# A change to a kernel

A Trainium2 kernel in Tile. Each change is traced through the code before it is run; then its result is given, and at the end why.

## The inputs

From the reference program:

~~~python
D_MODEL = 1024
BATCH = 1
SEQ = 256
DEPTH = 2
MLSTM_INNER = 2 * D_MODEL
MLSTM_HEADS = 4
MLSTM_HEAD_DIM = MLSTM_INNER // MLSTM_HEADS
MLSTM_CONV = 4
QKV_BLOCK = 4
MLSTM_CHUNK = 128
S5_GROUP = 16
S5_GROUPS = D_MODEL // S5_GROUP
S5_STATE = 64
S5_CHUNK = 128
DT_MIN = 0.001
DT_MAX = 0.1
D_FF = 2816
N_EXPERTS = 8
TOP_K = 2
N_EVEN = (DEPTH + 1) // 2
N_ODD = DEPTH // 2
DEEPNORM_ALPHA = (2 * DEPTH) ** 0.25
DEEPNORM_BETA = (8 * DEPTH) ** -0.25
LN_EPS = 1e-5
GRID_W = 64
CTX_LEN = 256
N_MIXERS = 3
EPS = 1e-6
ROPE_BASE = 10000.0
Q_BLOCK = 128
N_MOD = 6
MLA_HEADS = 8
MLA_NOPE = 128
MLA_ROPE = 64
MLA_V = 128
MLA_Q_RANK = 384
MLA_KV_RANK = 256
HG_HEADS = 8
HG_DK = D_MODEL // HG_HEADS
HG_DV = D_MODEL // HG_HEADS
HG_CHUNK = 64
DF_HEADS = 8
DF_DQK = D_MODEL // (2 * DF_HEADS)
DF_DV = 2 * DF_DQK
D_FF_2 = -(-(8 * D_MODEL) // (3 * 256)) * 256
N_MLA = (DEPTH + N_MIXERS - 1) // N_MIXERS
N_HG = (DEPTH + N_MIXERS - 2) // N_MIXERS
N_DF = DEPTH // N_MIXERS
def setup_inputs(seed=0):
    out = dict(first_inputs(seed))
    for name, value in second_inputs(seed + 1).items():
        if name != "x":
            out[name + "_2"] = value
    return out
def setup_inputs(seed=0):
    import zlib
    import numpy as np
    out = dict(_drawn_inputs(seed))
    spreads = {}
    factors = {'ada_b': 3.279,
     'ln_mix_g': 2.729,
     'ln_mix_b': 2.83,
     'ln_ffn_g': 2.924,
     'ln_ffn_b': 2.824,
     'mlstm_conv_b': 6.962,
     'mlstm_norm_w': 8.0,
     'mlstm_skip': 8.0,
     's5_lambda_re': 64.0,
     's5_lambda_im': 40.512,
     's5_b_re': 64.0,
     's5_b_im': 64.0,
     's5_c_re': 46.016,
     's5_c_im': 64.0,
     's5_log_dt': 55.424,
     's5_b_glu': 6.132,
     'norm1_w_2': 7.053,
     'norm2_w_2': 6.452,
     'mla_q_norm_w_2': 8.0,
     'mla_kv_norm_w_2': 8.0,
     'mla_qn_w_2': 8.0,
     'mla_qr_w_2': 8.0,
     'mla_kn_w_2': 8.0,
     'mla_kr_w_2': 8.0,
     'hg_o_norm_w_2': 27.082}
    for name, (base, spread) in spreads.items():
        noise = np.random.default_rng([zlib.crc32(name.encode()), seed]).standard_normal(out[name].shape)
        drawn = base * np.exp(spread * noise) if base else spread * noise
        out[name] = jnp.asarray(drawn.astype(out[name].dtype))
    for name, factor in factors.items():
        out[name] = (out[name] * factor).astype(out[name].dtype)
    return out
~~~

## The kernel

This version passes the check below. Parts that the changes do not touch are left out, as marked.

~~~python
import math
from contextlib import ExitStack
import numpy as np
import concourse.bass as bass
import concourse.tile as tile
from concourse import mybir
F32 = mybir.dt.float32
FR = mybir.dt.float32r
I32 = mybir.dt.int32
U32 = mybir.dt.uint32
AF = mybir.ActivationFunctionType
OP = mybir.AluOpType
AX = mybir.AxisListType
PSUM = bass.MemoryType.PSUM
P = 128
D = 1024
T = 256
NT = 2
KD = 8
FF = 2816
KF = 22
NE = 8
# ... lines 23 to 68 left out
    oh = np.zeros((4, 4, P), f)
    for h in range(4):
        oh[h, h] = 1.0
# ... lines 72 to 212 left out
class Ring:
    def __init__(self, K, pre, raw, half, dma):
        self.K, self.pre, self.raw, self.half, self.dma = K, pre, raw, half, dma
    def load(self, src, shape):
        K = self.K
# ... lines 218 to 220 left out
    def split(self, src, shape):
        K = self.K
        h = K.wp.tile([P] + list(shape), FR, name=self.pre + "wh", tag=self.pre + "wh", bufs=self.half)
        l = K.wp.tile([P] + list(shape), FR, name=self.pre + "wl", tag=self.pre + "wl", bufs=self.half)
        K.split(h, l, src)
        return h, l
class Kern:
    def __init__(self, tc, A, cats, ctx, dbg=None):
        self.tc, self.nc, self.A, self.cats, self.ctx = tc, tc.nc, A, cats, ctx
        self.dbg = dbg or {}
        self.E = {}
        self.cp = ctx.enter_context(tc.tile_pool(name="cp", bufs=1))
        self.wp = ctx.enter_context(tc.tile_pool(name="wp", bufs=1))
        self.xp = ctx.enter_context(tc.tile_pool(name="xp", bufs=1))
        self.rp = ctx.enter_context(tc.tile_pool(name="rp", bufs=1))
        self.dp = ctx.enter_context(tc.tile_pool(name="dp", bufs=1, space=bass.MemoryType.DRAM))
# ... lines 237 to 242 stand in the diff
        t = pool.tile([P, n], F32, name=name)
# ... lines 244 to 251 left out
    def psum(self, name="mm", bufs=None):
        return self.ps.tile([P, 512], F32, name=name, tag="mm", bufs=self.n_ps)
# ... lines 254 to 256 left out
    def split(self, h, l, src):
        self.nc.scalar.copy(h, src)
        self.nc.vector.tensor_sub(l, src, h.bitcast(F32))
# ... lines 260 to 264 left out
    def rsqrt(self, v, n, pool):
        V = self.nc.vector
        t = pool.tile([P, n], I32, name="rq_t", tag="rq_t", bufs=2)
        V.tensor_scalar(t, v.bitcast(I32), 1, None, op0=OP.logical_shift_right)
# ... lines 269 to 273 left out
        for i in range(4):
            V.tensor_tensor(a, y, y, op=OP.mult)
            V.tensor_tensor(a, a, v, op=OP.mult)
            V.tensor_scalar(a, a, -0.5, 1.5, op0=OP.mult, op1=OP.add)
# ... lines 278 to 283 stand in the diff
        for m in range(2):
# ... lines 285 to 290 stand in the diff
        k = 0
        for src, per in units:
            raw = self.ring.load(src, [per, n])
            step = max(1, 1024 // n)
            for a in range(0, per, step):
                b = min(per, a + step)
                h, l = self.ring.split(raw[:, a:b], [b - a, n])
                for kk in range(b - a):
                    for t in range(nt):
                        ts = slice(t * P, (t + 1) * P)
# ... lines 301 to 306 stand in the diff
        raw = self.ring.load(src, [per, 512])
        for a in range(0, per, 2):
            h, l = self.ring.split(raw[:, a:a + 2], [2, 512])
            for kk in range(2):
                k = a + kk
# ... lines 312 to 317 stand in the diff
            p = self.psum("tp")
# ... lines 319 to 339 left out
        return self.rp.tile([P, D], F32, name=name, tag="row", bufs=self.n_row)
    def row_load(self, vec):
        t = self.row("rowl")
        self.nc.gpsimd.dma_start(t, bass.AP(tensor=vec.tensor, offset=vec.offset, ap=[[0, P], [1, D]]))
        return t
    def ada_init(self):
        nc, CC = self.nc, self.CC
        self.cs = self.cp.tile([P, KD, 32], F32, name="cs")
        nc.vector.memset(self.cs, 0.0)
        for j, c in enumerate(("c", "c2", "cc")):
            nc.scalar.activation(self.cs[:, :, j], CC[c], AF.Silu)
# ... lines 351 to 357 stand in the diff
        for _ in range(min(n, len(self.ada_todo))):
            l, ch, hf = self.ada_todo.pop(0)
            c0, c1 = (0, 1) if l < 2 else (1, 3) if l == 2 or ch < 2 else (1, 2)
            w = c1 - c0
            n_ = 2 * ch + hf
            p = self.psum("ada")
            for kh in range(2):
                raw = self.ring.load(self.A[f"ada{l}"][n_, kh], [4, 512])
                for j in range(4):
                    nc.tensor.matmul(p[32 * j:32 * j + 32], lhsT=self.cs[:, 4 * kh + j, :], rhs=raw[:, j],
# ... lines 368 to 395 stand in the diff
    def gate(self, l, ch, i=0):
        self.ada_until(l, ch)
        return self.row_load(self.gates[l, ch][i:i + 1])
    def fold(self, l, ch, i):
        V = self.nc.vector
        sh, sc = self.mod(l, ch), self.mod(l, ch + 1)
# ... lines 402 to 408 left out
        sh, sc = self.mod(l + 2, ch, i), self.mod(l + 2, ch + 1, i)
# ... lines 410 to 415 left out
        for hf in range(2):
# ... lines 417 to 424 left out
        nc.scalar.activation(r, r, AF.Identity, bias=nb, scale=z)
# ... lines 426 to 431 left out
        return self.xp.tile([P, NT, D], F32, name=name, tag="x", bufs=2)
# ... lines 433 to 441 left out
    def mlstm(self, uh, ul, evac_out, before_out):
        nc, tc, A, C = self.nc, self.tc, self.A, self.C
        V, S, Te = nc.vector, nc.scalar, nc.tensor
        with ExitStack() as st:
            mp = st.enter_context(tc.tile_pool(name="ml", bufs=1))
            M = self.load_cat("cml", mp)
            def proj(n, h):
                w = mp.tile([P, 4, P], F32, name="W" + n)
                nc.gpsimd.tensor_tensor(
                    w.rearrange("p m (b o) -> p m b o", o=4),
                    M["w" + n][:, 4 * h:4 * h + 4, None, :].to_broadcast([P, 4, 32, 4]),
                    C["mask4"].rearrange("p (b o) -> p b o", o=4)[:, None].to_broadcast([P, 4, 32, 4]), op=OP.mult)
                return w
# ... lines 455 to 461 stand in the diff
                        M["t" + n][:, m, None, :].to_broadcast([P, 32, 4]),
                        C["mask4"].rearrange("p (b o) -> p b o", o=4), op=OP.mult)
# ... lines 464 to 471 left out
            for u in range(8):
                def ev(p, u=u):
                    nc.any.tensor_copy(xm[:, 2 * u:2 * u + 2], p)
# ... lines 475 to 481 stand in the diff
                        V.scalar_tensor_tensor(xa[:, d:], xm[:, m, :T - d], M["cw"][:, m, j:j + 1], xa[:, d:],
                                               op0=OP.mult, op1=OP.add)
                    S.activation(xc[:, m], xa, AF.Silu)
            pg = self.psum("pg")
            for i in range(32):
                j = i % 4
# ... lines 488 to 494 stand in the diff
            Te.matmul(pi[:4, T:], lhsT=C["selF"], rhs=ga, start=True, stop=True)
# ... lines 496 to 513 left out
            for t in range(NT):
                ts = slice(t * P, (t + 1) * P)
                Te.transpose(pc[:, 8 * t:8 * t + 4], a[:, ts], C["ident"][:4, :4])
                Te.transpose(pc[:, 8 * t + 4:8 * t + 8], b[:, ts], C["ident"][:4, :4])
            col = mp.tile([P, NT, 2, 4], F32, name="col")
# ... lines 519 to 528 stand in the diff
                    for g in range(2):
# ... lines 530 to 535 left out
                for t in range(NT):
                    p = self.psum("v")
                    for i in range(4):
                        m = 4 * h + i
# ... lines 540 to 558 stand in the diff
                S.activation(dm, dm, AF.Exp)
                psc = self.psum("psc")
                for i in range(4):
                    Te.matmul(psc[:, 0:T], lhsT=kT[:, i, 0:P], rhs=qT[:, i, :], start=(i == 0), stop=(i == 3))
# ... lines 563 to 568 stand in the diff
                Te.matmul(pd[:, 1:2], lhsT=dm[:, P:T], rhs=one, start=True, stop=False)
                Te.matmul(pd[:, 1:2], lhsT=dm[:, T:384], rhs=one, start=False, stop=True)
                pn = [self.psum("pn") for _ in range(NT)]
                Te.matmul(pn[0], lhsT=dm[:, 0:P], rhs=v[:, 0], start=True, stop=True)
                Te.matmul(pn[1], lhsT=dm[:, P:T], rhs=v[:, 0], start=True, stop=False)
                Te.matmul(pn[1], lhsT=dm[:, T:384], rhs=v[:, 1], start=False, stop=True)
                sc = mp.tile([P, 6, NT], F32, name="sc", bufs=2)
# ... lines 576 to 588 left out
                V.tensor_scalar(vv, vv, LN_EPS, None, op0=OP.add)
# ... lines 590 to 608 stand in the diff
                    evac_out(t, hf, acc[hf][t])
    def swiglu(self, uh, ul, w13, w2, w2t, evac_out):
        nc, tc = self.nc, self.tc
        with ExitStack() as st:
            fp = st.enter_context(tc.tile_pool(name="ff", bufs=1))
            acc = [[self.psum("acc") for _ in range(NT)] for _ in range(2)]
            def up(g):
                per = min(4, KF - 4 * g)
                hh = fp.tile([P, 4, T], FR, name="hh", bufs=2)
                hl = fp.tile([P, 4, T], FR, name="hl", bufs=2)
                for i in range(per):
                    def ev(p, i=i):
                        sg = fp.tile([P, T], F32, name="sg", bufs=3)
                        nc.scalar.activation(sg, p[:, 0], AF.Silu)
                        nc.vector.tensor_tensor(sg, sg, p[:, 1], op=OP.mult)
                        self.split(hh[:, i], hl[:, i], sg)
                    self.lin_ws(w13[4 * g + i], uh, ul, KD, ev)
                    yield hh, hl, per
            def down(g, hh, hl, per):
                for hf in range(2):
                    src = w2[hf, g] if per == 4 else w2t[hf, 0]
                    self.acc_xs(src, hh, hl, acc[hf], g == 0, per < 4, per)
# ... lines 631 to 642 left out
        V, S = nc.vector, nc.scalar
        k = cos
        V.tensor_scalar(k, ph, 1.0 / (2 * math.pi), 12582912.0, op0=OP.mult, op1=OP.add)
        V.tensor_scalar(k, k, 12582912.0, None, op0=OP.subtract)
# ... lines 647 to 650 left out
        S.activation(cos, cos, AF.Sin, bias=self.halfpi, scale=-1.0)
        S.activation(sin, ph, AF.Sin)
    def s5_prep(self, sp):
        V, S = self.nc.vector, self.nc.scalar
        K = self.K5 = self.load_cat("cs5", sp)
# ... lines 656 to 684 left out
        V.tensor_tensor(den, den, t0, op=OP.add)
# ... lines 686 to 688 left out
        V.tensor_tensor(t0, t0, t1, op=OP.add)
        V.tensor_tensor(kr, t0, den, op=OP.mult)
        V.tensor_tensor(t0, pi[:, 1], K["lr"], op=OP.mult)
        V.tensor_tensor(t1, am, K["li"], op=OP.mult)
        V.tensor_tensor(t0, t0, t1, op=OP.subtract)
        V.tensor_tensor(ki, t0, den, op=OP.mult)
# ... lines 695 to 704 left out
        V.tensor_scalar(th4, th, 4.0, None, op0=OP.mult)
# ... lines 706 to 723 left out
        nc, C, K, sp = self.nc, self.C, self.K5, self.sp
        V, S, Te = nc.vector, nc.scalar, nc.tensor
# ... lines 726 to 768 left out
        V, S, Te, Po = nc.vector, nc.scalar, nc.tensor, nc.gpsimd
# ... lines 770 to 835 left out
    def glu(self, gh, gl, evac_out):
        nc, A = self.nc, self.A
        V, S = nc.vector, nc.scalar
        bv, bg = self.row_load(A["glub"][0]), self.row_load(A["glub"][1])
        st = ExitStack()
        gp = st.enter_context(self.tc.tile_pool(name="glu", bufs=2))
        for c in range(4):
            def ev(t, p, c=c):
                f = slice(256 * c, 256 * c + 256)
                sg = gp.tile([P, 256], F32, name="glu_g")
                V.tensor_tensor(sg, p[:, 256:], bg[:, f], op=OP.add)
                S.activation(sg, sg, AF.Sigmoid)
                vl = gp.tile([P, 256], F32, name="glu_v")
                V.tensor_tensor(vl, p[:, :256], bv[:, f], op=OP.add)
                V.tensor_tensor(vl, vl, sg, op=OP.mult)
                evac_out(t, f, vl)
            self.lin_xs([(A["glu"][c, kh], 4) for kh in range(2)], gh, gl, KD, NT, ev)
        st.close()
    def moe(self, n, G, B, after_u, acc):
        nc, tc, A, C = self.nc, self.tc, self.A, self.C
        V, S, Te, Po = nc.vector, nc.scalar, nc.tensor, nc.gpsimd
        with ExitStack() as st:
            mp = st.enter_context(tc.tile_pool(name="moe", bufs=1))
            K = self.load_cat("cmoe", mp)
# ... lines 860 to 870 left out
            sel = mp.tile([P, NT, NE], F32, name="sel")
# ... lines 872 to 880 left out
                c1 = mp.tile([P, NE, NE], F32, name="c1", bufs=2)
# ... lines 882 to 916 left out
                oh = mp.tile([P, NT, 2, P], FR, name="oh", tag="oh", bufs=1)
# ... lines 918 to 924 left out
            def gather(oh, n):
                w = n * P
                xh = mp.tile([P, KD, 2 * P], FR, name="xh", tag="xh", bufs=2)
                xl = mp.tile([P, KD, 2 * P], FR, name="xl", tag="xl", bufs=2)
                for kk in range(0, KD, 2):
                    p = self.psum("gx")
                    for j in range(2):
                        k = kk + j
                        for t in range(NT):
                            for c, src in enumerate((th_, tl_)):
                                Te.matmul(p[:, j * T:j * T + w], lhsT=src[:, t, k * P:(k + 1) * P],
                                          rhs=oh[:, t, :n].rearrange("p a b -> p (a b)"),
# ... lines 937 to 994 stand in the diff
            over = nc.values_load(mxi[0:1, 0:1], min_val=0, max_val=T,
                                  skip_runtime_bounds_check_because="a count of at most 256 tokens")
            with tc.If(over > P):
# ... lines 998 to 1009 stand in the diff
        nc.scalar.dma_start(x, A["x"].rearrange("(t p) d -> p t d", p=P))
        sh, sc = self.mod(0, 0), self.mod(0, 1)
        uh, ul = self.uT()
        self.affine_T([x[:, t] for t in range(NT)], sc, sh, uh, ul)
# ... lines 1014 to 1020 left out
        uh, ul = self.uT()
# ... lines 1022 to 1025 left out
        r2 = self.xtile("r")
        s5s = ExitStack()
        sp = s5s.enter_context(self.tc.tile_pool(name="s5w", bufs=1))
# ... lines 1029 to 1048 left out
        acc = self.xtile("acc")
# ... lines 1050 to 1060 left out
        sq = pool.tile([P, 512], F32, name="sq", tag="sq", bufs=1)
# ... lines 1062 to 1077 left out
    def add_gated(self, x, gate):
        nc = self.nc
        def ev(t, hf, p):
            s = slice(hf * 512, (hf + 1) * 512)
            tmp = self.xp.tile([P, 512], F32, name="gtd", tag="ada_acc", bufs=2)
            nc.vector.tensor_tensor(tmp, p, gate[:, s], op=OP.mult)
            nc.vector.tensor_tensor(x[:, t, s], x[:, t, s], tmp, op=OP.add)
        return ev
    def rope(self, dst, src, t, nh, pool):
        V = self.nc.vector
# ... lines 1088 to 1094 stand in the diff
        tv = tmp.rearrange("p h (x f d) -> p h x f d", x=2, f=2)
        kv = K["sin"][:, t].rearrange("p (x f d) -> p x f d", x=2, f=2)
# ... lines 1097 to 1100 left out
        V.tensor_tensor(dst, dst, tmp, op=OP.add)
    def mla_project(self, uh, ul, pool, q, k, v, k0, rope):
        nc, A, C, K = self.nc, self.A, self.C, self.KA
        V, S, Te, Po = nc.vector, nc.scalar, nc.tensor, nc.gpsimd
        cqh = pool.tile([P, 3, T], FR, name="cqh", tag="cqh", bufs=1)
        cql = pool.tile([P, 3, T], FR, name="cql", tag="cql", bufs=1)
        ckh = pool.tile([P, 2, T], FR, name="ckh", tag="ckh", bufs=1)
        ckl = pool.tile([P, 2, T], FR, name="ckl", tag="ckl", bufs=1)
        pa = [self.psum("pa") for _ in range(NT)]
        pb = [self.psum("pb") for _ in range(NT)]
        for g in range(4):
            raw = self.ring.load(A["a_in"][g], [2, 704])
            for kk in range(2):
                h, l = self.ring.split(raw[:, kk], [704])
                kx = 2 * g + kk
                for t in range(NT):
# ... lines 1117 to 1136 stand in the diff
            self.split(cqh[:, :, ts], cql[:, :, ts], p[:, :384].rearrange("p (k t) -> p k t", k=3))
            p = self.psum("cT")
            for i in range(2):
                Te.transpose(p[:, i * P:(i + 1) * P], cn[:, 384 + i * P:384 + (i + 1) * P], C["ident"])
# ... lines 1141 to 1152 left out
            nc.any.tensor_copy(k[2][64:128, ks], p[64:128, :P])
        def heads(t, p, dst, off, ks, wcol):
            sq = pool.tile([P, 512], F32, name="sq", tag="sq", bufs=1)
            S.activation(sq[:, :512], p, AF.Square)
# ... lines 1157 to 1168 stand in the diff
            s8 = pool.tile([P, 8], F32, name="s8", tag="s8", bufs=2)
            V.reduce_sum(s8, sq[:, :512].rearrange("p (h d) -> p h d", h=8), axis=AX.X)
            z = self.rms(s8, 8, 64.0, pool)
            r1 = pool.tile([P, 8, 64], F32, name="r1", tag="r1", bufs=1)
            V.tensor_tensor(r1, p.rearrange("p (h d) -> p h d", h=8), z[:, :, None].to_broadcast([P, 8, 64]), op=OP.mult)
# ... lines 1174 to 1197 stand in the diff
        scale = 1.0 / math.sqrt(192.0)
        nk = n // P
        es, pts = {}, {}
        def scores(h, t):
            ts = slice(t * P, (t + 1) * P)
            p = self.psum("s")
            Te.matmul(p[:, :n], lhsT=q[0][:, h, ts], rhs=k[0][:, h, :n], start=True, stop=False)
            Te.matmul(p[:, :n], lhsT=q[1][:, h // 2, ts], rhs=k[1 + h % 2][:, :n], start=False, stop=True)
# ... lines 1206 to 1212 stand in the diff
        def turn(h, t):
            ts = slice(t * P, (t + 1) * P)
            if t == 0:
                pts[h] = pool.tile([P, 4, T], F32, name="pt", tag="pt", bufs=2)
            p = self.psum("pT")
            for j in range(nk):
                Te.transpose(p[:, j * P:(j + 1) * P], es[h, t][:, j * P:(j + 1) * P], C["ident"])
            nc.any.tensor_copy(pts[h][:, :nk, ts], p[:, :n].rearrange("p (j t) -> p j t", j=nk))
        def out(h):
            p = self.psum("o")
            for j in range(nk):
                Te.matmul(p[:, :T], lhsT=vs(j)[:, h * P:(h + 1) * P], rhs=pts[h][:, j], start=(j == 0), stop=(j == nk - 1))
            self.split(oh[:, h], ol[:, h], p[:, :T])
# ... lines 1226 to 1236 left out
        for hf in range(2):
            self.lin_xs([(w[hf, i], 4) for i in range(2)], oh, ol, KD, NT, lambda t, p, hf=hf: ev(t, hf, p))
    def mla_layer(self, x, xc):
        nc, tc, A = self.nc, self.tc, self.A
# ... lines 1241 to 1245 left out
            kn = ap.tile([P, 8, 512], F32, name="kn")
# ... lines 1247 to 1256 left out
                q = (ap.tile([P, 8, T], F32, name="qn", tag="qn", bufs=1), ap.tile([P, 4, T], F32, name="qr", tag="qr", bufs=1))
# ... lines 1258 to 1274 left out
        nc, K = self.nc, self.KH
        V, S = nc.vector, nc.scalar
# ... lines 1277 to 1280 left out
        S.activation(e, a, AF.Exp, scale=-1.0)
        S.activation(e, e, AF.Ln, bias=1.0)
        V.scalar_tensor_tensor(lnl, d, 0.0, e, op0=OP.min, op1=OP.subtract)
        V.tensor_scalar(d, d, -1.0, None, op0=OP.mult)
        V.scalar_tensor_tensor(ln1, d, 0.0, e, op0=OP.min, op1=OP.subtract)
        V.tensor_tensor(dif, ln1, lnl, op=OP.subtract)
# ... lines 1287 to 1289 left out
        V, S, Po = nc.vector, nc.scalar, nc.gpsimd
        o = 8 * dr + 4 * hg
        bc = lambda a: a[:, o:o + 4, None].to_broadcast([P, 4, T])
        e = hp.tile([P, 4, T], F32, name="ge", tag="h_Qt", bufs=2)
        S.activation(e, z, AF.Abs)
        S.activation(e, e, AF.Exp, scale=-1.0)
        S.activation(e, e, AF.Ln, bias=1.0)
        V.scalar_tensor_tensor(e, z, 0.0, e, op0=OP.min, op1=OP.subtract)
        V.tensor_tensor(z, e, z, op=OP.subtract)
        Po.tensor_tensor(z, z, bc(self.ln1), op=OP.add)
        S.activation(k, z, AF.Exp)
        V.tensor_tensor(e, e, bc(self.ldif), op=OP.add)
        S.activation(z, e, AF.Abs)
        S.activation(z, z, AF.Exp, scale=-1.0)
        S.activation(z, z, AF.Ln, bias=1.0)
        V.scalar_tensor_tensor(lf, e, 0.0, z, op0=OP.max, op1=OP.add)
        Po.tensor_tensor(lf, lf, bc(self.lnl), op=OP.add)
    def hg_in(self, part, hg, uh, ul, dst, func=None):
        nc = self.nc
        for u in range(2):
            def ev(p, u=u):
                o = dst[:, 2 * u:2 * u + 2]
                if func is None:
                    nc.any.tensor_copy(o, p)
                else:
                    nc.scalar.activation(o, p, func)
            self.lin_ws(self.A["h_in"][part, 2 * hg + u], uh, ul, KD, ev)
    def hg_ctx(self, uh, ul, Sf, Sb, hp):
        nc, C, A = self.nc, self.C, self.A
        V, S, Te, Po = nc.vector, nc.scalar, nc.tensor, nc.gpsimd
        K = self.load_cat("chc", hp)
# ... lines 1321 to 1352 left out
        nc, C, K, A = self.nc, self.C, self.KH, self.A
        V, S, Te, Po = nc.vector, nc.scalar, nc.tensor, nc.gpsimd
        acc = [[self.psum("acc") for _ in range(NT)] for _ in range(2)]
# ... lines 1356 to 1441 left out
                ho = hp.tile([P, 4, P], F32, name="ho", tag="hho", bufs=1)
# ... lines 1443 to 1446 left out
        for hf in range(2):
# ... lines 1448 to 1450 left out
        nc, tc, A = self.nc, self.tc, self.A
# ... lines 1452 to 1472 left out
        uh, ul = self.uT()
# ... lines 1474 to 1476 left out
        nc, A = self.nc, self.A
# ... lines 1478 to 1483 left out
def build(tc, A, cats, out, dbg=None, only2=False):
    with ExitStack() as ctx:
        K = Kern(tc, A, cats, ctx, dbg)
        K.n_row = 4
        K.CC = K.load_cat("ccd", K.cp)
# ... lines 1489 to 1502 left out
    A = {n: nc.dram_tensor(n, a.shape, F32, kind="ExternalInput").ap() for n, a in arrays.items()}
# ... lines 1504 to 1508 left out
~~~

## The check

Each version is built for the chip and then run in the instruction-level simulator with its race detector on. The run must end, and the outputs must be finite and agree with the reference within bounds. A version can fail by a data race, a semaphore race, a deadlock, NaN or inf, wrong values, a read of memory that it has not written, or a refusal by the build. The simulator fills memory that was never written with NaN and refuses most reads of bytes that still belong to an earlier tile. Tile gives a tile its slot at its first write; tiles of one tag take their slots in the order in which the code first writes them, while other ready work may be reordered; a deadlock over slots is found when the kernel is built.

## Change 1, to the kernel above

~~~diff
--- before.py
+++ after.py
@@ -237,6 +237,7 @@
         self.ps = ctx.enter_context(tc.tile_pool(name="ps", bufs=1, space=PSUM))
         self.ring = Ring(self, "", 3, 3, self.nc.sync)
         self.n_ps = 8
+        self.now, self.later = 0, []
         self.C = self.load_cat("cst", self.cp)
     def load_cat(self, name, pool, dma=None):
         n = self.A[name].shape[1]
@@ -278,6 +279,17 @@
             V.tensor_tensor(z, y, a, op=OP.mult)
             y = z
         return z
+    def defer(self, fn, d=1):
+        self.later.append((self.now + d, fn))
+    def tick(self):
+        self.now += 1
+        due = [f for w, f in self.later if w <= self.now]
+        self.later = [(w, f) for w, f in self.later if w > self.now]
+        for f in due:
+            f()
+    def flush(self):
+        while self.later:
+            self.tick()
     def lin_ws(self, unit, Xh, Xl, kt, evac):
         raw = self.ring.load(unit, [2, kt, P])
         p = self.psum()
@@ -285,6 +297,7 @@
             h, l = self.ring.split(raw[:, m], [kt, P])
             for k in range(kt):
                 self.mm3(p[:, m * T:(m + 1) * T], h[:, k], l[:, k], Xh[:, k], Xl[:, k], k == 0, k == kt - 1)
+        self.tick()
         evac(p.rearrange("p (m t) -> p m t", m=2))
     def lin_xs(self, units, Xh, Xl, kt, nt, evac, n=512):
         ps = [self.psum() for _ in range(nt)]
@@ -301,6 +314,7 @@
                         self.mm3(ps[t][:, :n], Xh[:, k, ts], Xl[:, k, ts], h[:, kk], l[:, kk], k == 0, k == kt - 1)
                     k += 1
         assert k == kt
+        self.tick()
         for t in range(nt):
             evac(t, ps[t])
     def acc_xs(self, src, Xh, Xl, ps, first, last, per=4):
@@ -312,6 +326,7 @@
                 for t, p in enumerate(ps):
                     ts = slice(t * P, (t + 1) * P)
                     self.mm3(p, Xh[:, k, ts], Xl[:, k, ts], h[:, kk], l[:, kk], first and k == 0, last and k == per - 1)
+        self.tick()
     def affine_T(self, srcs, G, B, dh, dl=None):
         nc = self.nc
         for kk in range(0, KD, 2):
@@ -351,7 +366,7 @@
         self.ab = CC["b"].rearrange("p (l c k) -> p l c k", l=4, c=6)
         for ch in (1, 4):
             nc.vector.tensor_scalar(self.ab[:, :, ch], self.ab[:, :, ch], 1.0, None, op0=OP.add)
-        self.mods, self.gates = {}, {}
+        self.mods, self.gates, self.ada_fin = {}, {}, []
         self.ada_todo = [(l, ch, hf) for l in range(4) for ch in range(6) for hf in range(2)]
     def ada_pump(self, n):
         nc = self.nc
@@ -368,28 +383,40 @@
                                      start=(kh == 0), stop=(kh == 1), tile_position=(0, 32 * j))
             acc = self.xp.tile([P, 512], F32, name="ada_acc", tag="ada_acc", bufs=2)
             nc.any.tensor_copy(acc, p)
-            q = self.psum("adb")
-            if ch % 3 < 2:
-                if hf == 0:
-                    self.mods[l, ch] = self.cp.tile([P, KD, w], F32, name=f"mod{l}{ch}")
-                for k in range(4):
-                    nc.tensor.matmul(q[:, k * w:(k + 1) * w], lhsT=acc[:, k * P:(k + 1) * P], rhs=self.C["sel"][:, c0:c1],
-                                     start=True, stop=True)
-                ks = slice(4 * hf, 4 * hf + 4)
-                nc.vector.tensor_tensor(self.mods[l, ch][:, ks], q[:, :4 * w].rearrange("p (k w) -> p k w", k=4),
-                                        self.ab[:, l, ch, ks, None].to_broadcast([P, 4, w]), op=OP.add)
-            else:
-                if hf == 0:
-                    self.gates[l, ch] = self.dp.tile([w, D], F32, name=f"gate{l}{ch}")
-                nc.tensor.matmul(q[:w], lhsT=self.C["sel"][:, c0:c1], rhs=acc, start=True, stop=True)
-                b = self.A["adab"][l:l + 1, n_ * 512:(n_ + 1) * 512]
-                bt = self.xp.tile([2, 512], F32, name="ada_bt", tag="ada_bt", bufs=2)
-                nc.gpsimd.dma_start(bt[:w], bass.AP(tensor=b.tensor, offset=b.offset, ap=[[0, w], [1, 512]]))
-                nc.vector.scalar_tensor_tensor(bt[:w], q[:w], 1.0 if l < 2 else 0.0, bt[:w], op0=OP.add, op1=OP.add)
-                nc.gpsimd.dma_start(self.gates[l, ch][:, hf * 512:(hf + 1) * 512], bt[:w])
+            if len(self.ada_fin) == 2:
+                self.ada_finish()
+            self.ada_fin.append((l, ch, hf, c0, w, acc))
+            self.defer(self.ada_finish)
+    def ada_finish(self):
+        nc = self.nc
+        if not self.ada_fin:
+            return
+        l, ch, hf, c0, w, acc = self.ada_fin.pop(0)
+        q = self.psum("adb")
+        sel = self.C["sel"][:, c0:c0 + w]
+        if ch % 3 < 2:
+            if hf == 0:
+                self.mods[l, ch] = self.cp.tile([P, KD, w], F32, name=f"mod{l}{ch}")
+            for k in range(4):
+                nc.tensor.matmul(q[:, k * w:(k + 1) * w], lhsT=acc[:, k * P:(k + 1) * P], rhs=sel, start=True, stop=True)
+            ks = slice(4 * hf, 4 * hf + 4)
+            nc.vector.tensor_tensor(self.mods[l, ch][:, ks], q[:, :4 * w].rearrange("p (k w) -> p k w", k=4),
+                                    self.ab[:, l, ch, ks, None].to_broadcast([P, 4, w]), op=OP.add)
+            return
+        if hf == 0:
+            self.gates[l, ch] = self.dp.tile([w, D], F32, name=f"gate{l}{ch}")
+        nc.tensor.matmul(q[:w], lhsT=sel, rhs=acc, start=True, stop=True)
+        n = 2 * ch + hf
+        b = self.A["adab"][l:l + 1, n * 512:(n + 1) * 512]
+        bt = self.xp.tile([2, 512], F32, name="ada_bt", tag="ada_bt", bufs=2)
+        nc.gpsimd.dma_start(bt[:w], bass.AP(tensor=b.tensor, offset=b.offset, ap=[[0, w], [1, 512]]))
+        nc.vector.scalar_tensor_tensor(bt[:w], q[:w], 1.0 if l < 2 else 0.0, bt[:w], op0=OP.add, op1=OP.add)
+        nc.gpsimd.dma_start(self.gates[l, ch][:, hf * 512:(hf + 1) * 512], bt[:w])
     def ada_until(self, l, ch):
         while self.ada_todo and self.ada_todo[0] <= (l, ch, 1):
             self.ada_pump(1)
+        while self.ada_fin and self.ada_fin[0][:2] <= (l, ch):
+            self.ada_finish()
     def mod(self, l, ch, i=0):
         self.ada_until(l, ch)
         return self.mods[l, ch][:, :, i]
@@ -455,7 +482,7 @@
             G = mp.tile([P, 32, 32], F32, name="G")
             V.memset(G, 0.0)
             for m in range(16):
-                td = mp.tile([P, 3, P], F32, name="td", bufs=1)
+                td = mp.tile([P, 3, P], F32, name="td", tag="hn", bufs=2)
                 for j, n in enumerate("qkv"):
                     nc.gpsimd.tensor_tensor(
                         td[:, j].rearrange("p (b o) -> p b o", o=4),
@@ -475,7 +502,7 @@
                 self.lin_ws(A["w_in"][u], uh, ul, KD, ev)
                 self.ada_pump(1)
                 for m in (2 * u, 2 * u + 1):
-                    xa = mp.tile([P, T], F32, name="xa", bufs=2)
+                    xa = mp.tile([P, T], F32, name="xa", tag="dm", bufs=2)
                     S.activation(xa, xm[:, m], AF.Identity, bias=M["cb"][:, m:m + 1], scale=M["cw"][:, m, 3:4])
                     for j in range(3):
                         d = 3 - j
@@ -488,7 +515,7 @@
                 src = xc[:, i] if i < 16 else xm[:, i - 16]
                 Te.matmul(pg[32 * j:32 * j + 32, :T], lhsT=G[:, i], rhs=src, start=(i < 4), stop=(i >= 28),
                           tile_position=(0, 32 * j))
-            ga = mp.tile([P, T], F32, name="ga")
+            ga = mp.tile([P, T], F32, name="ga", tag="ho", bufs=1)
             V.tensor_copy(ga, pg[:, :T])
             pi = self.psum("pi")
             Te.matmul(pi[:4, :T], lhsT=C["selI"], rhs=ga, start=True, stop=True)
@@ -519,10 +546,16 @@
             V.tensor_copy(col, pc[:, :16])
             self.dump("ml_col", col)
             acc = [[self.psum("acc") for _ in range(NT)] for _ in range(2)]
-            for h in range(4):
+            st_ = {}
+            def z_unit(h, u):
+                if u == 0:
+                    st_["nz", h] = mp.tile([P, 4, T], F32, name="nz", bufs=2)
+                nz = st_["nz", h]
+                def ev(p):
+                    S.activation(nz[:, 2 * u:2 * u + 2], p, AF.Silu)
+                self.lin_ws(A["w_in"][8 + 2 * h + u], uh, ul, KD, ev)
+            def qkv(h):
                 W = {n: proj(n, h) for n in "qkv"}
-                hTh = mp.tile([P, 4, T], FR, name="hTh")
-                hTl = mp.tile([P, 4, T], FR, name="hTl")
                 qT = mp.tile([P, 4, T], F32, name="qT", bufs=1)
                 kT = mp.tile([P, 4, T], F32, name="kT", bufs=1)
                 for n, dst in (("q", qT), ("k", kT)):
@@ -540,19 +573,17 @@
                         Te.matmul(p[:, i * P:(i + 1) * P], lhsT=xm[:, m, t * P:(t + 1) * P], rhs=W["v"][:, i],
                                   start=True, stop=True)
                     nc.any.tensor_copy(v[:, t], p)
-                nz = mp.tile([P, 4, T], F32, name="nz", bufs=1)
-                for u in range(2):
-                    def ev(p, u=u):
-                        S.activation(nz[:, 2 * u:2 * u + 2], p, AF.Silu)
-                    self.lin_ws(A["w_in"][8 + 2 * h + u], uh, ul, KD, ev)
-                    self.ada_pump(1)
+                nz = st_["nz", h]
                 for i in range(4):
                     m = 4 * h + i
                     V.scalar_tensor_tensor(xc[:, m], xc[:, m], M["sk"][:, m:m + 1], nz[:, i], op0=OP.mult, op1=OP.mult)
                     V.tensor_scalar(nz[:, i], nz[:, i], M["nw"][:, m:m + 1], None, op0=OP.mult)
+                st_["qkv", h] = qT, kT, v
+            def scores(h):
+                qT, kT, v = st_["qkv", h]
                 pm = self.psum("pm")
                 Te.matmul(pm[:, :T], lhsT=C["oneh"][:, h], rhs=mx, start=True, stop=True)
-                dm = mp.tile([P, 384], F32, name="dm", bufs=2)
+                dm = st_["dm", h] = mp.tile([P, 384], F32, name="dm", tag="dm", bufs=2)
                 V.scalar_tensor_tensor(dm[:, 0:P], pm[:, 0:P], col[:, 0, 0, h:h + 1], C["cap"], op0=OP.add, op1=OP.min)
                 V.tensor_scalar(dm[:, P:T], pm[:, P:T], col[:, 0, 0, h:h + 1], None, op0=OP.add)
                 V.scalar_tensor_tensor(dm[:, T:], pm[:, P:T], col[:, 1, 0, h:h + 1], C["cap"], op0=OP.add, op1=OP.min)
@@ -563,6 +594,8 @@
                 for i in range(4):
                     Te.matmul(psc[:, T:384], lhsT=kT[:, i, P:T], rhs=qT[:, i, P:T], start=(i == 0), stop=(i == 3))
                 V.scalar_tensor_tensor(dm, psc[:, :384], 512.0 ** -0.5, dm, op0=OP.mult, op1=OP.mult)
+            def values(h):
+                dm, v = st_["dm", h], st_["qkv", h][2]
                 pd = self.psum("pd")
                 one = C["ones"][:, 0:1]
                 Te.matmul(pd[:, 0:1], lhsT=dm[:, 0:P], rhs=one, start=True, stop=True)
@@ -590,19 +623,46 @@
                 z = self.rsqrt(vv, NT, mp)
                 V.tensor_tensor(r, r, z, op=OP.mult)
                 V.scalar_tensor_tensor(mu, mu, -1.0, r, op0=OP.mult, op1=OP.mult)
+                hns = st_["hn", h] = []
+                for t in range(NT):
+                    hn = mp.tile([P, 512], F32, name="hn", tag="hn", bufs=2)
+                    S.activation(hn, pn[t], AF.Identity, bias=mu[:, t:t + 1], scale=r[:, t:t + 1])
+                    hns.append(hn)
+            def turned(h):
+                hTh = mp.tile([P, 4, T], FR, name="hTh")
+                hTl = mp.tile([P, 4, T], FR, name="hTl")
+                nz = st_["nz", h]
                 for t in range(NT):
                     ts = slice(t * P, (t + 1) * P)
-                    hn = mp.tile([P, 512], F32, name="hn", bufs=1)
-                    S.activation(hn, pn[t], AF.Identity, bias=mu[:, t:t + 1], scale=r[:, t:t + 1])
                     p = self.psum("hT")
                     for i in range(4):
-                        Te.transpose(p[:, i * P:(i + 1) * P], hn[:, i * P:(i + 1) * P], C["ident"])
-                    ho = mp.tile([P, 4, P], F32, name="ho", bufs=1)
+                        Te.transpose(p[:, i * P:(i + 1) * P], st_["hn", h][t][:, i * P:(i + 1) * P], C["ident"])
+                    ho = mp.tile([P, 4, P], F32, name="ho", tag="ho", bufs=1)
                     V.tensor_tensor(ho, p.rearrange("p (k t) -> p k t", k=4), nz[:, :, ts], op=OP.mult)
                     V.tensor_tensor(ho, ho, xc[:, 4 * h:4 * h + 4, ts], op=OP.add)
                     self.split(hTh[:, :, ts], hTl[:, :, ts], ho)
+                st_["hT", h] = hTh, hTl
+            def out(h):
                 for hf in range(2):
-                    self.acc_xs(A["w_out"][hf, h], hTh, hTl, acc[hf], h == 0, h == 3)
+                    self.acc_xs(A["w_out"][hf, h], *st_["hT", h], acc[hf], h == 0, h == 3)
+            for h in range(5):
+                if h < 4:
+                    z_unit(h, 0)
+                if h:
+                    values(h - 1)
+                if h < 4:
+                    z_unit(h, 1)
+                    qkv(h)
+                    self.ada_pump(1)
+                else:
+                    self.ada_pump(2)
+                if h:
+                    turned(h - 1)
+                if h < 4:
+                    scores(h)
+                self.ada_pump(1)
+                if h:
+                    out(h - 1)
             before_out()
             for hf in range(2):
                 for t in range(NT):
@@ -937,58 +997,64 @@
                                           start=(t == 0 and c == 0), stop=(t == 1 and c == 1))
                     self.affine_split(p, kk, G, B, xh, xl, w)
                 return xh, xl
-            def expert(e, oh, j, xh, xl):
+            def routes(e, oh, j):
                 o32 = oh[:, :, j].bitcast(F32)
                 p = self.psum("ge")
                 for t in range(NT):
                     Te.matmul(p[:, 0:NE], lhsT=o32[:, t], rhs=gt[:, t], start=(t == 0), stop=(t == 1))
-                ge = mp.tile([P, NE], F32, name="ge", tag="ge", bufs=2)
+                for t in range(NT):
+                    Te.transpose(p[:, (1 + t) * P:(2 + t) * P], o32[:, t], C["ident"])
+                ge = mp.tile([P, NE], F32, name="ge", tag="ge", bufs=4)
                 V.tensor_copy(ge, p[:, :NE])
-                p = self.psum("ot")
-                for t in range(NT):
-                    Te.transpose(p[:, t * P:(t + 1) * P], o32[:, t], C["ident"])
-                ot = mp.tile([P, NT, P], FR, name="ot", tag="ot", bufs=2)
-                nc.any.tensor_copy(ot, p[:, :T])
-                s = slice(j * P, (j + 1) * P)
-                ys = [self.psum("ys") for _ in range(2)]
-                def up(g):
-                    per = min(4, KF - 4 * g)
-                    hh = mp.tile([P, 4, P], FR, name="mhh", tag="mhh", bufs=2)
-                    hl = mp.tile([P, 4, P], FR, name="mhl", tag="mhl", bufs=2)
-                    for c in range(per // 2):
-                        def ev(t, p, c=c):
-                            sg = mp.tile([P, 256], F32, name="msg", tag="msg", bufs=2)
-                            S.activation(sg, p[:, :256], AF.Silu)
-                            V.tensor_tensor(sg, sg, p[:, 256:], op=OP.mult)
+                ot = mp.tile([P, NT, P], FR, name="ot", tag="ot", bufs=4)
+                nc.any.tensor_copy(ot, p[:, P:3 * P])
+                return ge[:, e:e + 1], ot
+            def output(ys, ge, ot):
+                yh, yl = (mp.tile([P, 2, 512], FR, name=n_, tag=n_, bufs=1) for n_ in ("yh", "yl"))
+                for hf in range(2):
+                    S.activation(yh[:, hf], ys[hf], AF.Copy, scale=ge)
+                    V.scalar_tensor_tensor(yl[:, hf], ys[hf], ge, yh[:, hf].bitcast(F32), op0=OP.mult, op1=OP.subtract)
+                def back():
+                    for hf in range(2):
+                        f = slice(512 * hf, 512 * hf + 512)
+                        for t in range(NT):
+                            q = self.psum("sc")
+                            Te.matmul(q, lhsT=ot[:, t], rhs=yh[:, hf], start=True, stop=False)
+                            Te.matmul(q, lhsT=ot[:, t], rhs=yl[:, hf], start=False, stop=True)
+                            V.tensor_tensor(acc[:, t, f], acc[:, t, f], q, op=OP.add)
+                self.defer(back)
+            def expert(e, xh, xl, route, ahead):
+                ge, ot = route
+                ys = []
+                def down(g, hh, hl, per):
+                    if g == 0:
+                        ys.extend(self.psum("ys") for _ in range(2))
+                    for hf in range(2):
+                        src = A["m2"][e, hf, g] if per == 4 else A["m2t"][e, hf, 0]
+                        self.acc_xs(src, hh, hl, ys[hf:hf + 1], g == 0, per < 4, per)
+                    if per < 4:
+                        output(ys, ge, ot)
+                for c in range(11):
+                    g, i = c // 2, c % 2
+                    if i == 0:
+                        hh = mp.tile([P, 4, P], FR, name="mhh", tag="mhh", bufs=3)
+                        hl = mp.tile([P, 4, P], FR, name="mhl", tag="mhl", bufs=3)
+                    def ev(t, p, i=i, hh=hh, hl=hl):
+                        sg = mp.tile([P, 256], F32, name="msg", tag="msg", bufs=2)
+                        S.activation(sg, p[:, :256], AF.Silu)
+                        V.tensor_tensor(sg, sg, p[:, 256:], op=OP.mult)
+                        def turn():
                             q = self.psum("mT")
                             for a in range(2):
                                 Te.transpose(q[:, a * P:(a + 1) * P], sg[:, a * P:(a + 1) * P], C["ident"])
-                            self.split(hh[:, 2 * c:2 * c + 2], hl[:, 2 * c:2 * c + 2], q[:, :T].rearrange("p (a b) -> p a b", a=2))
-                        self.lin_xs([(A["m13"][e, 2 * g + c, kh], 4) for kh in range(2)], xh[:, :, s], xl[:, :, s], KD, 1, ev)
-                        yield hh, hl, per
-                def down(g, hh, hl, per):
-                    for hf in range(2):
-                        src = A["m2"][e, hf, g] if per == 4 else A["m2t"][e, hf, 0]
-                        self.acc_xs(src, hh, hl, ys[hf:hf + 1], g == 0, per < 4, per)
-                last = None
-                for g in range(6):
-                    for i, now in enumerate(up(g)):
-                        if i == 0 and last:
-                            down(*last)
-                    last = (g,) + now
-                down(*last)
-                for hf in range(2):
-                    f = slice(512 * hf, 512 * hf + 512)
-                    yg = mp.tile([P, 512], F32, name="yg", tag="yg", bufs=1)
-                    S.activation(yg, ys[hf], AF.Copy, scale=ge[:, e:e + 1])
-                    yh = mp.tile([P, 512], FR, name="yh", tag="yh", bufs=1)
-                    yl = mp.tile([P, 512], FR, name="yl", tag="yl", bufs=1)
-                    self.split(yh, yl, yg)
-                    for t in range(NT):
-                        q = self.psum("sc")
-                        Te.matmul(q, lhsT=ot[:, t], rhs=yh, start=True, stop=False)
-                        Te.matmul(q, lhsT=ot[:, t], rhs=yl, start=False, stop=True)
-                        V.tensor_tensor(acc[:, t, f], acc[:, t, f], q, op=OP.add)
+                            self.split(hh[:, 2 * i:2 * i + 2], hl[:, 2 * i:2 * i + 2],
+                                       q[:, :T].rearrange("p (a b) -> p a b", a=2))
+                        self.defer(turn)
+                    self.lin_xs([(A["m13"][e, c, kh], 4) for kh in range(2)], xh, xl, KD, 1, ev)
+                    if i == 1 or c == 10:
+                        self.defer(lambda g=g, hh=hh, hl=hl, per=2 + 2 * i: down(g, hh, hl, per), 2)
+                    if c in ahead:
+                        ahead[c]()
             V.memset(acc, 0.0)
             pos1 = mp.tile([P, NT, NE], F32, name="pos1")
             V.tensor_scalar(pos1, pos[:, :NT], -128.0, None, op0=OP.add)
@@ -998,12 +1064,20 @@
                 for e in range(NE):
                     oh = places(1, e, 1)
                     xh, xl = gather(oh, 1)
-                    expert(e, oh, 0, xh, xl)
-            for e in range(0, NE, 2):
+                    expert(e, xh[:, :, :P], xl[:, :, :P], routes(e, oh, 0), {})
+                    self.flush()
+            pair, route = {}, {}
+            def prepare(e):
                 oh = places(0, e, 2)
-                xh, xl = gather(oh, 2)
+                pair[e] = gather(oh, 2)
                 for j in range(2):
-                    expert(e + j, oh, j, xh, xl)
+                    route[e + j] = routes(e + j, oh, j)
+            prepare(0)
+            for e in range(NE):
+                s = slice(e % 2 * P, e % 2 * P + P)
+                xh, xl = (a[:, :, s] for a in pair[e - e % 2])
+                expert(e, xh, xl, route[e], {3: lambda: prepare(e + 1)} if e % 2 and e + 1 < NE else {})
+            self.flush()
     def block1(self):
         nc, A = self.nc, self.A
         x = self.xtile("x0")
@@ -1088,7 +1162,7 @@
         K = self.KA
         def tab(a):
             return K[a][:, t, None, :].to_broadcast([P, nh, 64])
-        tmp = pool.tile([P, 8, 64], F32, name="rp", tag="rp", bufs=1)
+        tmp = pool.tile([P, 8, 64], F32, name="rp", tag="sq", bufs=1)
         tmp = tmp[:, :nh]
         V.tensor_tensor(dst, src, tab("cos"), op=OP.mult)
         sv = src.rearrange("p h (x f d) -> p h x f d", x=2, f=2)
@@ -1117,20 +1191,25 @@
                     ts = slice(t * P, (t + 1) * P)
                     self.mm3(pa[t][:, :384], uh[:, kx, ts], ul[:, kx, ts], h[:, :384], l[:, :384], kx == 0, kx == 7)
                     self.mm3(pb[t][:, :320], uh[:, kx, ts], ul[:, kx, ts], h[:, 384:], l[:, 384:], kx == 0, kx == 7)
+        self.ada_pump(1)
+        cns = []
         for t in range(NT):
-            ts = slice(t * P, (t + 1) * P)
             ss = pool.tile([P, 3], F32, name="ss3", tag="ss3", bufs=2)
             parts = ((pa[t][:, :384], 384, 0), (pb[t][:, :256], 256, 384), (pb[t][:, 256:320], 64, 704))
             for i, (src, n, _) in enumerate(parts):
                 self.sumsq(src, n, pool, ss[:, i:i + 1])
                 V.tensor_scalar(ss[:, i:i + 1], ss[:, i:i + 1], 1.0 / n, None, op0=OP.mult)
             z = self.rms(ss, 3, 1.0, pool)
-            cn = pool.tile([P, 704], F32, name="cn", tag="cn", bufs=1)
+            cn = pool.tile([P, 704], F32, name="cn", tag="cn", bufs=2)
             off = 0
             for i, (src, n, ro) in enumerate(parts):
                 V.scalar_tensor_tensor(cn[:, off:off + n], src, z[:, i:i + 1], K["row"][:, ro:ro + n] if i < 2 else
                                        K["row"][:, 704:768], op0=OP.mult, op1=OP.mult)
                 off += n
+            cns.append(cn)
+        self.ada_pump(1)
+        for t, cn in enumerate(cns):
+            ts = slice(t * P, (t + 1) * P)
             p = self.psum("cT")
             for i in range(3):
                 Te.transpose(p[:, i * P:(i + 1) * P], cn[:, i * P:(i + 1) * P], C["ident"])
@@ -1157,12 +1236,14 @@
             s4 = pool.tile([P, 4], F32, name="s4", tag="s4", bufs=2)
             V.reduce_sum(s4, sq[:, :512].rearrange("p (h d) -> p h d", h=4), axis=AX.X)
             z = self.rms(s4, 4, float(P), pool)
-            hn = pool.tile([P, 4, P], F32, name="hn4", tag="pe", bufs=2)
+            hn = pool.tile([P, 4, P], F32, name="hn4", tag="pe", bufs=3)
             V.tensor_tensor(hn, p.rearrange("p (h d) -> p h d", h=4), z[:, :, None].to_broadcast([P, 4, P]), op=OP.mult)
-            q_ = self.psum("hT")
-            for i in range(4):
-                Te.transpose(q_[:, i * P:(i + 1) * P], hn[:, i], C["ident"])
-            S.activation(dst[:, off:off + 4, ks], q_.rearrange("p (h t) -> p h t", h=4), AF.Copy, scale=wcol)
+            def turn():
+                q_ = self.psum("hT")
+                for i in range(4):
+                    Te.transpose(q_[:, i * P:(i + 1) * P], hn[:, i], C["ident"])
+                S.activation(dst[:, off:off + 4, ks], q_.rearrange("p (h t) -> p h t", h=4), AF.Copy, scale=wcol)
+            self.defer(turn)
         def ropes(t, p):
             sq = pool.tile([P, 512], F32, name="sq", tag="sq", bufs=1)
             S.activation(sq[:, :512], p, AF.Square)
@@ -1174,24 +1255,34 @@
             Po.tensor_tensor(r1, r1, K["row"][:, None, 640:704].to_broadcast([P, 8, 64]), op=OP.mult)
             r2 = r1
             if rope:
-                r2 = pool.tile([P, 8, 64], F32, name="r2", tag="r2", bufs=1)
+                r2 = pool.tile([P, 8, 64], F32, name="r2", tag="r2", bufs=2)
                 self.rope(r2, r1, t, 8, pool)
-            q_ = self.psum("rT")
-            for i in range(4):
-                Te.transpose(q_[:, i * P:(i + 1) * P], r2[:, 2 * i:2 * i + 2].rearrange("p h d -> p (h d)"), C["ident"])
-            nc.any.tensor_copy(q[1][:, :, t * P:(t + 1) * P], q_.rearrange("p (h t) -> p h t", h=4))
-        for c in range(4):
+            def turn():
+                q_ = self.psum("rT")
+                for i in range(4):
+                    Te.transpose(q_[:, i * P:(i + 1) * P], r2[:, 2 * i:2 * i + 2].rearrange("p h d -> p (h d)"), C["ident"])
+                nc.any.tensor_copy(q[1][:, :, t * P:(t + 1) * P], q_.rearrange("p (h t) -> p h t", h=4))
+            self.defer(turn)
+        def uq(c):
             if c < 2:
-                ev = lambda t, p, c=c: heads(t, p, k[0], 4 * c, slice(k0 + t * P, k0 + (t + 1) * P), K["kn"])
-            else:
-                ev = lambda t, p, c=c: nc.any.tensor_copy(v[:, t, 512 * (c - 2):512 * (c - 1)], p)
-            self.lin_xs([(A["a_ukv"][c], 2)], ckh, ckl, 2, NT, ev)
-        for c in range(3):
-            if c < 2:
-                ev = lambda t, p, c=c: heads(t, p, q[0], 4 * c, slice(t * P, (t + 1) * P), K["qn"])
+                ev = lambda t, p: heads(t, p, q[0], 4 * c, slice(t * P, (t + 1) * P), K["qn"])
             else:
                 ev = ropes
             self.lin_xs([(A["a_uq"][c], 3)], cqh, cql, 3, NT, ev)
+        def ukv(c):
+            if c < 2:
+                ev = lambda t, p: heads(t, p, k[0], 4 * c, slice(k0 + t * P, k0 + (t + 1) * P), K["kn"])
+            else:
+                ev = lambda t, p: nc.any.tensor_copy(v[:, t, 512 * (c - 2):512 * (c - 1)], p)
+            self.lin_xs([(A["a_ukv"][c], 2)], ckh, ckl, 2, NT, ev)
+        uq(2)
+        ukv(0)
+        uq(0)
+        ukv(1)
+        uq(1)
+        ukv(2)
+        ukv(3)
+        self.flush()
     def attend(self, q, k, vs, n, pool, oh, ol):
         nc, C = self.nc, self.C
         V, S, Te, Po = nc.vector, nc.scalar, nc.tensor, nc.gpsimd
@@ -1206,7 +1297,7 @@
             st = pool.tile([P, 4], F32, name="smx", tag="smx", bufs=4)
             V.reduce_max(st[:, 0:1], p[:, :n], axis=AX.X)
             V.tensor_scalar(st[:, 1:2], st[:, 0:1], -scale, None, op0=OP.mult)
-            e = es[h, t] = pool.tile([P, 512], F32, name="pe", tag="pe", bufs=2)
+            e = es[h, t] = pool.tile([P, 512], F32, name="pe", tag="pe", bufs=3)
             S.activation(e[:, :n], p[:, :n], AF.Exp, bias=st[:, 1:2], scale=scale, accum_out=st[:, 2:3])
             V.reciprocal(st[:, 3:4], st[:, 2:3])
             V.tensor_scalar(e[:, :n], e[:, :n], st[:, 3:4], None, op0=OP.mult)
~~~

### Trace

1. Hunks in order.
   - Kern gains `now`, `later`, `defer`, `tick`, `flush`.
   - `lin_ws` and `lin_xs` call `tick` before evacuating; `acc_xs` calls it after its matmuls.
   - `ada_pump` now ends at the copy into `acc` (tag `ada_acc`, 2 slots); a deferred `ada_finish` does the `adb` matmuls.
   - `td` moves to tag `hn` (2), `xa` to `dm` (2), `ga` to `ho` (1).
   - The mLSTM head loop becomes `z_unit`, `qkv`, `scores`, `values`, `turned`, `out`, skewed by one head; `nz` gets 2 slots.
   - `moe` splits into `routes`, `output`, `expert` with deferred `turn`, `down`, `back`; `mhh`/`mhl` get 3 slots, `ge`/`ot` get 4.
   - `rp` shares tag `sq`; `cn`, `pe` and `r2` gain a slot; MLA transposes are deferred and its projections reordered.

2. Scheduler. `tick` does `self.now += 1`, takes `due` in list order, keeps the rest in `later`, then runs each `f()`. A deferred function that calls `acc_xs` re-enters `tick` while the outer `due` list is half run. This matters only for deferred functions containing a linear, and `down` in `moe` is one.

3. `ada_acc`. Does a third `acc` deadlock on two slots? At h=4, `self.ada_pump(2)` fills `ada_fin`, `turned` has no tick, and `self.ada_pump(1)` writes `nc.any.tensor_copy(acc, p)` before `if len(self.ada_fin) == 2: self.ada_finish()`. The copy waits for the first `acc`, whose last reader is the later `adb` matmul. That matmul needs only the first `acc` and a bank; the `acc` accumulators hold 4 of 8 banks, the `ada` tile one, and the `hT` tiles drain without the copy. Other ready work may be reordered, so the matmul goes first. No cycle.

4. `gtd` shares that tag. In `lin_xs` the tick precedes `evac`, so pending finishes are emitted before `gtd`. After mLSTM, `out(3)` ticks twice, and all three deferred finishes come due at the first, so `ada_fin` is empty at `evac_out`. Early finishes make the surplus deferred calls return at `if not self.ada_fin`. `ada_until` drains entries up to (l, ch) before `mod` reads its tile.

5. mLSTM tiles. Iteration h=1: `z_unit(1,0)` writes the second `nz`; `values(0)` reads `dm` and `v` of head 0 before `qkv(1)` writes a new `v`; `turned(0)` reads both `hn` tiles and `nz` 0; `scores(1)` writes a second `dm`; `out(0)` reads `hTh`. At h=2 `nz` slot 0 is free because its last reader, `turned(0)`, came in h=1. At h=4 only head 3's tail runs, with its `nz`, `v` and `dm` intact. `ga`'s printed readers, the `selI` and `selF` matmuls, precede the first `ho`; lines 496 to 513 are left out. These close.

6. `routes`. Columns 0:8 of `p` are a finished accumulation; the transposes go to 128:384. The Trainium skill's PSUM page says `first_mm` clears bits over the bank but leaves data, and nothing accumulates in columns 0:8 afterwards, so `ge` is safe.

7. `expert`, first trips, with `now`=0.
   - c=0: tick to 1; `turn0` due 2.
   - c=1: tick to 2 runs `turn0`; `turn1` due 3, `down0` due 4.
   - c=2: tick to 3 runs `turn1`; `turn2` due 4.
   - c=3: tick to 4, due [`down0`, `turn2`]. `down0` runs two `acc_xs`, whose ticks move `now` to 5 and 6 with `later` empty; then `turn2` runs. `turn3` due 7, `down1` due 8.
   - Both halves of group 0 exist before `down0`.

   Middle trip, c=5: tick to 8, due [`down1`, `turn4`], nested ticks to 9 and 10, `turn5` due 11, `down2` due 12. Group 1 was written by `turn2` and `turn3`. Good.

8. Last trips. Each odd c adds 2 nested ticks, so after c=9's tick `now`=18: its due list was [`down3`, `turn8`] at 16, then nested 17 and 18. `ev` defers `turn9` at 19; `down4` goes to 20.
   - c=10: tick to 19 runs `turn9`. Its `ev` defers `turn10` at 20. Because of `if i == 1 or c == 10`, `down5` (per=2) is deferred in the same trip, at 21.
   - `later` is now [`down4` 20, `turn10` 20, `down5` 21].

   Question: does `turn10` run before `down5`?

9. The next tick is c=0 of the next expert, or `self.flush()`. `now`=20; outer `due`=[`down4`, `turn10`]; `later`=[`down5`]. `down4` runs first. Its hf=0 `acc_xs(A["m2"][e, hf, 4], ...)` ends with `self.tick()`: `now`=21, `due`=[`down5`]. So `down5` runs inside `down4`, while `turn10` still waits in the outer list.

   `down5` calls `acc_xs` with the `hh`/`hl` of g=5. The only writer of those tiles is `self.split(hh[:, 2 * i:2 * i + 2], ...)` in `turn10`, with i=0, so slices 0:2. `acc_xs` reads `Xh[:, 0]` and `Xh[:, 1]` at once. The group's tiles are created at c=10, so no earlier trip wrote them under these objects. The emitted program reads both tiles before any instruction writes them.

10. Can scheduling undo it? Dependencies are traced in emission order. The read has no earlier write to wait on, and the later `split` becomes at most a write after that read. Tile gives a slot at first write, so the read even precedes the tile's slot. The nesting is Python control flow, identical for every expert and in the `tc.If(over > P)` body, where `flush` provides the tick.

11. Consequences of the same nesting. `down5` has `per < 4`, so `output(ys, ge, ot)` is emitted before `down4` adds its hf=1 part to `ys[1]`; that half of the result would miss group 4. This second fault comes behind the first.

12. MLA, briefly. `heads` calls `self.defer(turn)` after the tick; these turns contain no linear, so nothing nests. The `cn` pair has 2 slots and both are read after being written. In the order `uq(2)`, `ukv(0)`, ... each tile's turn runs at the next linear's tick, and `self.flush()` closes before `attend`. In `ropes`, `rp` on tag `sq` comes after `reduce_sum` has used `sq`. This closes.

13. Weighing. The slot questions in steps 3 to 5 close. The read in step 9 is certain on every schedule, happens for every expert, and comes before the wrong sum of step 11. The expected failure is a read of `mhh`/`mhl` of group 5 that nothing has written.

Verdict before the run: it reads memory that it has not written, or goes out of bounds (chance of passing: 4 in 100).

### Result

The version read memory that it had not written, or went out of bounds.

~~~text
RuntimeError: Attempt to read data for sbuf tensor mhh_15157 (id: 2681) accessed memory that's potentially conflicting with
  - mhh_14701 (line 1040, 
~~~

## Trying a fix

Step 9 found it: mhh_15157 is likely group 5's `hh`; mhh_14701 (line 1040) is the earlier tile its bytes may conflict with. The message is cut there. `tick` must not re-enter, which also cures step 11. Entering `tc.If(over > P)` must carry no pending call inside.

~~~diff
--- before.py
+++ after.py
@@ -238,5 +238,5 @@
         self.ring = Ring(self, "", 3, 3, self.nc.sync)
         self.n_ps = 8
-        self.now, self.later = 0, []
+        self.now, self.later, self.busy = 0, [], False
         self.C = self.load_cat("cst", self.cp)
     def load_cat(self, name, pool, dma=None):
@@ -283,4 +283,7 @@
         self.later.append((self.now + d, fn))
     def tick(self):
+        if self.busy:
+            return
+        self.busy = True
         self.now += 1
         due = [f for w, f in self.later if w <= self.now]
@@ -288,4 +291,5 @@
         for f in due:
             f()
+        self.busy = False
     def flush(self):
         while self.later:
@@ -1061,4 +1065,5 @@
             over = nc.values_load(mxi[0:1, 0:1], min_val=0, max_val=T,
                                   skip_runtime_bounds_check_because="a count of at most 256 tokens")
+            self.flush()
             with tc.If(over > P):
                 for e in range(NE):
~~~

From `now` 0, `down4` and `turn10` run at 12 and `down5` at 13, after both halves of group 4; `back` follows at 14. The next expert's `down0` comes at 15, so the `ys` pairs do not overlap, and three `mhh` slots suffice. The added `flush` does nothing when `later` is empty. The remaining risk is a fault in left-out code or a slot cycle that the first failure hid; both look less likely than a pass. Chance of passing: 82 in 100.

The patched version passed the check.

The run confirms the order that the patch sets; it was not run on a chip. Making nested ticks inert cures the fault. Nested ticks no longer advance `now`, so some calls come due a linear later, and the deferral and the overlap stay. The `flush` before `tc.If(over > P)` guesses at left-out lines: nothing printed shows a call pending there, and no run tested it alone, so it is not proven.

## Why change 1 failed

The deciding rule is that a tile's read must be emitted after its write. It comes from the code, where a tick inside a queued function could start calls ahead of those that the outer `due` list still held.

Before the change nothing was queued: `up` finished both halves of a group in line, and `down(*last)` came after it.

On a chip (not run) the code gives those matmuls stale bytes too: harm, not only an objection.

The trace in hindsight. The forecast before the run was right, and step 9 decided it.

Step 8 is false in "Each odd c adds 2 nested ticks": `c`=1 runs only `turn0` and adds none. Trips 3, 5, 7 and 9 add 8, and with 10 ordinary ticks `now`=18, so its later numbers stand.

The second fault of step 11 follows from the code, but the message does not report it. The patched version lacks it, because a nested tick no longer runs anything.

The patched version keeps the `ada_acc`, mLSTM and MLA code, so the doubts of steps 3 to 5 and 12 are settled for the check. Step 5 leaned partly on left-out lines.

To carry over. When a change queues work to run on a tick, check whether a queued function can itself tick, and run the last, partial group by hand to see whether its consumer can overtake a producer still waiting in the outer list.
